# A change to a kernel

A Trainium2 kernel in Tile for eight cores. Each change is traced through the code before it is run; then its result is given, and at the end why.

## The inputs

From the reference program:

~~~python
D_MODEL = 1024
BATCH = 1
SEQ = 256
DEPTH = 2
D_MIX = D_MODEL
HG_HEADS = 4
HG_WIDTH = D_MIX // 4
HG_HEAD_DIM = HG_WIDTH // HG_HEADS
HG_KEY_DIM = 64
HG_CHUNK = 16
LRU_WIDTH = D_MIX // 4
LRU_BLOCKS = 4
LRU_BLOCK_DIM = LRU_WIDTH // LRU_BLOCKS
CONV_WIDTH = 4
LRU_C = 8.0
DA_WIDTH = D_MIX - HG_WIDTH - LRU_WIDTH
DA_HEADS = 4
DA_HEAD_DIM = DA_WIDTH // (2 * DA_HEADS)
Q_BLOCK = 128
D_FF = 3584
N_EXPERTS = 8
TOP_K = 2
N_DENSE = (DEPTH + 1) // 2
N_MOE = DEPTH // 2
DN_ALPHA = (2.0 * DEPTH) ** 0.25
DN_BETA = (8.0 * DEPTH) ** -0.25
EPS = 1e-5
PROJ_SIZES = (HG_HEADS * HG_KEY_DIM, HG_HEADS * HG_KEY_DIM, HG_WIDTH, HG_WIDTH,
              LRU_WIDTH, LRU_WIDTH, DA_WIDTH, DA_WIDTH, DA_WIDTH)
PROJ_SPLITS = tuple(sum(PROJ_SIZES[:i + 1]) for i in range(len(PROJ_SIZES) - 1))
D_PROJ = sum(PROJ_SIZES)
kernel_name = 'hybrid_hgrn2_rglru_diffattn_moe_deepnorm'
~~~

The reference program's inputs, by name, type and shape, before any split over the cores:

~~~text
x: bfloat16 [1, 256, 1024]
w_in: bfloat16 [2, 1024, 3072]
w_out: bfloat16 [2, 1024, 1024]
hg_lb_logits: bfloat16 [2, 256]
hg_norm_g: bfloat16 [2, 256]
lru_conv_w: bfloat16 [2, 4, 256]
lru_conv_b: bfloat16 [2, 256]
lru_wa: bfloat16 [2, 4, 64, 64]
lru_ba: bfloat16 [2, 256]
lru_wx: bfloat16 [2, 4, 64, 64]
lru_bx: bfloat16 [2, 256]
lru_lambda: bfloat16 [2, 256]
da_lq1: bfloat16 [2, 64]
da_lk1: bfloat16 [2, 64]
da_lq2: bfloat16 [2, 64]
da_lk2: bfloat16 [2, 64]
da_norm_g: bfloat16 [2, 512]
ln1_g: bfloat16 [2, 1024]
ln1_b: bfloat16 [2, 1024]
ln2_g: bfloat16 [2, 1024]
ln2_b: bfloat16 [2, 1024]
ffn_wg: bfloat16 [1, 1024, 3584]
ffn_wu: bfloat16 [1, 1024, 3584]
ffn_wd: bfloat16 [1, 3584, 1024]
router_w: bfloat16 [1, 1024, 8]
moe_wg: bfloat16 [1, 8, 1024, 3584]
moe_wu: bfloat16 [1, 8, 1024, 3584]
moe_wd: bfloat16 [1, 8, 3584, 1024]
~~~

## The kernel

This version passes the check below. Parts that the changes do not touch are left out, as marked.

~~~python
import math
import ml_dtypes
import numpy as np
import concourse.bass as bass
from concourse import mybir
from concourse.dve_ops import TENSOR_MUL_SAT
BF = mybir.dt.bfloat16
F32 = mybir.dt.float32
ACT = mybir.ActivationFunctionType
ALU = mybir.AluOpType
AX = mybir.AxisListType
GROUPS = [list(range(8))]
ALPHA = float((2.0 * 2) ** 0.25)
EPS = 1e-5
EMAX = 2.0 ** 60
H4 = ("core_b", "hbm")
ALL8 = ("core_a", "core_b", "hbm")
def input_shard_spec():
    return {
        "hg_lb_logits": (None, H4),
        "hg_norm_g": (None, H4),
        "lru_conv_w": (None, None, H4),
# ... lines 23 to 36 left out
def _level_tables():
    u = np.arange(128)
    mats, masks = [], []
    for L in (64, 32, 16, 8, 4, 2, 1):
        A = np.zeros((128, 128), np.float32)
        M = np.zeros((128, 128), np.float32)
# ... lines 43 to 55 left out
def _const_tables():
    bf = ml_dtypes.bfloat16
    mats, masks, pre_q, pre_k = _level_tables()
    ident = np.eye(128, dtype=np.float32)
    upper = (np.arange(128)[:, None] < np.arange(128)[None, :]).astype(np.float32)
    iota = np.broadcast_to(np.arange(256, dtype=np.float32) - 256.0, (128, 256))
    q = np.arange(128)[:, None]
    k = np.arange(128)[None, :]
    causal = np.where(k <= q, 0.0, -1e30)
    keep = np.concatenate([ident, upper, iota, np.zeros((128, 128)), causal], axis=1)
    mix = np.concatenate(mats[:4] + [pre_k] + mats[4:] + [pre_q, masks[3], ident] + masks[4:], axis=1)
    return keep.astype(bf), mix.astype(bf)
def kernel(tc, ins, outs):
    nc = tc.nc
    out = outs[0]
    V, S, G, T = nc.vector, nc.scalar, nc.gpsimd, nc.tensor
# ... lines 72 to 79 left out
    ET = mybir.EngineType
    SYNC = mybir.DependencyInfo(mybir.DependencyClass.Sync, mybir.DependencyReason.DATA)
    from contextlib import ExitStack
    st = ExitStack()
    with st:
# ... lines 85 to 90 left out
        def ps(shape, dtype=F32, name="ps"):
            return psum_box[0].tile(shape, dtype, tag="ps", name=name)
        BLK = 14336
        OFF_FG, OFF_FU, OFF_FD, OFF_WO, OFF_WI, OFF_TBL = 0, 7168, 14336, 22528, 30720, 43008
        dmas = []
        gate = [None]
        def load(dst, src, lag=None):
            d = nc.sync.dma_start(out=dst, in_=src)
            if gate[0] is not None:
                tc.add_manual_dep(d.ins, gate[0].ins.name, SYNC, reason="exchange before bulk loads")
                gate[0] = None
            if lag and len(dmas) >= lag:
                tc.add_manual_dep(d.ins, dmas[-lag].ins.name, SYNC, reason="bounded queue")
            dmas.append(d)
            return d
        def w_in_tile(l):
            return wts.tile([128, 8, 704], BF, name=f"w_in{l}", offset=OFF_WI)
        def w_in_load(w, l, which, lag=None):
            src = ins["w_in"][l].rearrange("(k p) c -> p k c", p=128)
            plan = {
                "A": (64, 256 + 64 * hh + 1792 * role + 64 * rh, 128),
                "B": (192, 512 + 64 * hh + 1024 * role + 64 * rh, 128),
                "C": (384, 64 * hh + 2560 * role + 64 * rh, 128),
                "D": (576, 768 + 64 * hh + 256 * role, 64),
                "E": (640, 1280 + 64 * hh, 64),
            }
            for c in which:
                dst, off, n = plan[c]
                load(w[:, :, dst:dst + n], src[:, :, bass.ds(off, n)], lag)
        def w_in_dup(w, eng, dsts=(0, 512, 320)):
            for dst in dsts:
                eng.tensor_copy(w[:, :, dst:dst + 64], w[:, :, dst + 64:dst + 128])
        def w_out_load(l, lag=None):
            w = wts.tile([128, 2, 1024], BF, name=f"w_out{l}", offset=OFF_WO + 4096 * l)
            src = ins["w_out"][l]
            load(w[:, 0, :], src[bass.ds(64 * hh + 512 * role + 64 * rh, 128), :], lag)
            load(w[:, 1, :], src[bass.ds(64 * hh + 256, 128), :], lag)
            return w
        xin = moew.tile([128, 2, 1024], BF, name="xin", offset=7 * BLK)
        com = cst.tile([128, 768], BF, name="com")
        S.dma_start(out=com[:, 0:128], in_=keep_d[:, 0:128])
        load(xin[:, 0, :], ins["x"][0, 0:128, :])
        load(xin[:, 1, :], ins["x"][0, 128:256, :])
        mixt = wts.tile([128, 1792], BF, name="mixt", offset=OFF_TBL)
# ... lines 135 to 140 left out
        w_out = [w_out_load(0)]
        ident = com[:, 0:128]
        upper = com[:, 128:256]
        iota = com[:, 256:512]
# ... lines 145 to 148 left out
        ones64 = cst.tile([64, 64], BF, name="ones64")
        ones128 = cst.tile([128, 128], BF, name="ones128")
        ones1k = cst.tile([128, 128], BF, name="ones1k")
        onesb = cst.tile([128, 128], BF, name="onesb")
        zerob = cst.tile([128, 128], BF, name="zerob")
        onesf = cst.tile([128, 128], F32, name="onesf")
        epsc = cst.tile([128, 1], F32, name="epsc")
        rows = moew.tile([128, 128], BF, name="rows", offset=6 * BLK)
        rowl = moew.tile([128, 128], BF, name="rowl", offset=6 * BLK + 512)
# ... lines 158 to 166 left out
        lnq = cst.tile([128, 1], F32, name="lnq")
        V.memset(lnq[:], math.log(0.25))
        gwt = cst.tile([128, 2, 128], BF, name="gwt")
        V.memset(gwt[:], 0.0)
        gates_w = [gwt[:, l, :] for l in range(2)]
        lbl = moew.tile([128, 2, 64], BF, name="lbl", offset=6 * BLK + 256)
        rw = cst.tile([128, 8, 8], BF, name="rw")
# ... lines 174 to 176 left out
        q2.dma_start(out=rows[0:2, 0:64], in_=ins["lru_ba"][:, :])
        q2.dma_start(out=rows[0:2, 64:128], in_=ins["lru_bx"][:, :])
        q2.dma_start(out=rows[2:4, 0:64], in_=ins["lru_lambda"][:, :])
        q.dma_start(out=rows[42:44, 0:64], in_=ins["hg_lb_logits"][:, :])
        q.dma_start(out=gwt[0:64, :, 0:64], in_=ins["lru_wa"][:, 0].rearrange("l i j -> i l j"))
        q.dma_start(out=gwt[64:128, :, 64:128], in_=ins["lru_wx"][:, 0].rearrange("l i j -> i l j"))
        q2.dma_start(out=rows[4:6, :], in_=ins["da_norm_g"][:, :])
        q2.dma_start(out=rows[6:8, 0:64], in_=ins["hg_norm_g"][:, :])
        for i, n in enumerate(("da_lq1", "da_lk1", "da_lq2", "da_lk2")):
            q.dma_start(out=rows[8 + 2 * i:10 + 2 * i, 0:64], in_=ins[n][:, :])
        for i, n in enumerate(("ln1_g", "ln1_b", "ln2_g", "ln2_b")):
            q.dma_start(out=rowl[16 * i:16 * i + 16, :], in_=ins[n][:, :].rearrange("l (t c) -> (l t) c", c=128))
        q.dma_start(out=rw[:], in_=ins["router_w"][0].rearrange("(k p) e -> p k e", p=128))
        nc.gpsimd.dma_start(out=lbl[:], in_=ins["hg_lb_logits"][:, :].unsqueeze(0).broadcast_to([128, 2, 64]))
        ag = act.tile([128, 4, 8, 64], BF, name="ag")
        agq = [ag[:, i].rearrange("p s (k t) -> p s k t", k=2) for i in range(4)]
        def gathered(k):
            return agq[k // 2][:, :, k % 2, :]
        x2 = act.tile([128, 2, 8, 128], BF, name="x2")
        psum_cm = tc.psum_pool(name="psA", bufs=8)
        psum_box[0] = psum_cm.__enter__()
        def warm(n):
            pw_ = ps([128, 256], name="warm")
            for _ in range(n):
                T.matmul(pw_[:], onesb[:], filler[:], start=True, stop=True)
        filler = cst.tile([128, 256], BF, name="filler")
        V.memset(filler[:], 0.0)
        warm(3)
        for h in range(2):
            for g in range(2):
                pt = ps([128, 4, 128], BF, name="xT")
                for j in range(4):
                    kt = g * 4 + j
                    T.transpose(pt[:, j, :], xin[:, h, kt * 128:(kt + 1) * 128], ident)
                if g == 0:
                    V.tensor_copy(x2[:, h, 0:4, :], pt[:])
                else:
                    S.copy(x2[:, h, 4:8, :], pt[:])
        def split():
            for i in range(4):
                for h in range(2):
                    dst = x2[:, h, 2 * i:2 * i + 2].rearrange("p k (s t) -> p k s t", s=4)
                    src = agq[i][:, 4 * h:4 * h + 4].rearrange("p s k t -> p k s t")
                    if i < 3 and h == 1:
                        S.copy(dst, src)
                    else:
                        V.tensor_copy(dst, src)
        xo = act.tile([128, 256], F32, name="xo")
        V.tensor_copy(xo[:].rearrange("p (a k t) -> p a k t", a=1, k=8), x2[:, bass.ds(role, 1), :, bass.ds(hh * 32, 32)])
        warm(8)
        cols = cst.tile([128, 48], F32, name="cols")
        lnc = cst.tile([128, 64], F32, name="lnc")
        prm = cst.tile([128, 16], F32, name="prm")
        tl = cst.tile([128, 8], F32, name="tl")
        lb = cst.tile([128, 64], F32, name="lb")
        lp = cst.tile([128, 4], F32, name="lp")
        wdiag = [cst.tile([128, 4, 128], BF, name=f"wdiag{l}") for l in range(2)]
        def col(i, p0=0, p1=128):
            return cols[p0:p1, i:i + 1]
        def conv_diag(l):
            for j in range(4):
                V.tensor_scalar(wdiag[l][:, j, :], ident, col(32 + 4 * l + j), None, ALU.mult)
        def param_cols():
            V.tensor_copy(rows[32:44, 64:128], rows[32:44, 0:64])
            prow = ps([128, 128], BF, name="prow")
            T.transpose(prow[:], rows[:], ident)
            V.tensor_copy(cols[:], prow[:, 0:48])
        def params_rest():
            for l in range(2):
                li = 0.8 - 0.6 * math.exp(-0.3 * l)
                V.tensor_tensor(prm[:, 8 + l:9 + l], tl[:, 6 + l:7 + l], tl[:, 4 + l:5 + l], ALU.subtract)
                V.tensor_scalar(prm[:, 8 + l:9 + l], prm[:, 8 + l:9 + l], -li, None, ALU.add)
                V.tensor_scalar(prm[:, 10 + l:11 + l], cols[:, 4 + l:5 + l], 1.0 - li, None, ALU.mult)
        def late_params():
            prow = ps([128, 128], BF, name="prow")
            T.transpose(prow[:], rowl[:], ident)
            V.tensor_copy(lnc[:], prow[:, 0:64])
            V.tensor_tensor(tl[:, 2:3], cols[:, 43:44], cols[:, 42:43], ALU.subtract)
            V.tensor_tensor(lb[:], lbl[:, 0, :], lbl[:, 1, :], ALU.subtract)
            S.activation(tl[:, 2:3], tl[:, 2:3], ACT.Exp)
            S.activation(lb[:], lb[:], ACT.Exp)
            V.tensor_scalar(tl[:, 2:3], tl[:, 2:3], EMAX, None, ALU.min)
            S.activation(tl[:, 2:3], tl[:, 2:3], ACT.Ln, bias=1.0)
        def last_params():
            conv_diag(1)
            V.tensor_scalar(lb[:], lb[:], 1.0, EMAX, ALU.add, ALU.min)
            V.reciprocal(lb[:], lb[:])
            V.tensor_scalar(prm[:, 6:7], tl[:, 2:3], -1.0, None, ALU.mult)
        LAG = 4
        fgu = wts.tile([128, 8, 2, 448], BF, name="fgu", offset=OFF_FG)
        fgh = moew.tile([128, 8, 2, 64], BF, name="fgh", offset=6 * BLK + 2048)
        fwd = wts.tile([128, 4, 1024], BF, name="fwd", offset=OFF_FD)
        def load_ffn():
            for i, n in enumerate(("ffn_wg", "ffn_wu")):
                src = ins[n][0].rearrange("(k p) f -> p k f", p=128)
                for k2 in range(4):
                    load(fgu[:, 2 * k2:2 * k2 + 2, i, :], src[:, 2 * k2:2 * k2 + 2, :], LAG)
                G.tensor_copy(fgh[:, :, i, :], fgu[:, :, i, 0:64])
            src = ins["ffn_wd"][0]
            G.memset(fwd[0:64, 3, :], 0.0)
            load(fwd[64:128, 3, :], src[0:64, :], LAG)
            for c in range(3):
                load(fwd[:, c, :], src[64 + 128 * c:192 + 128 * c, :], LAG)
        mw = {}
        def moe_chunks():
            srcs = {}
            def place(i, kind, e):
                pool, b = (moew, i) if i < 8 else (wts, i - 8) if i < 10 else (moew, i - 10)
                if kind == "d":
                    mw[kind, e] = pool.tile([128, 7, 1024], BF, name=f"m{kind}{e}", offset=BLK * b)
                    srcs[kind] = ins["moe_wd"][0, e].rearrange("(c p) d -> p c d", p=128)
                else:
                    mw[kind, e] = pool.tile([128, 8, 896], BF, name=f"m{kind}{e}", offset=BLK * b)
                    srcs[kind] = ins["moe_wg" if kind == "g" else "moe_wu"][0, e].rearrange("(k p) f -> p k f", p=128)
                return mw[kind, e], srcs[kind]
            for i in range(9):
                t_, src = place(i, "gud"[i % 3], i // 3)
                for k in range(7 if i % 3 == 2 else 8):
                    load(t_[:, k, :], src[:, k, :], LAG)
                    yield
            for c in (slice(0, 384), slice(384, 896)):
                for i, kind in ((9, "g"), (10, "u")):
                    if c.start == 0:
                        place(i, kind, 3)
                    for k in range(0, 8, 2):
                        load(mw[kind, 3][:, k:k + 2, c], srcs[kind][:, k:k + 2, c], LAG)
                        yield
            t_, src = place(11, "d", 3)
            for g in range(4):
                c = slice(256 * g, 256 * g + 256)
                for k in (slice(0, 4), slice(4, 7)):
                    load(t_[:, k, c], src[:, k, c], LAG)
                    yield
        chunks = moe_chunks()
        def pump(n):
            for _ in range(n):
                next(chunks)
        def exchange(pieces, **how):
            n = len(pieces)
            with tc.collective(replica_groups=GROUPS, shared_outs=[d for d, _ in pieces], sems=n + 1) as cc:
                mine = cc.sems[n]
                incs = []
                for i, (dst, src) in enumerate(pieces):
                    incs.append(cc.remote_dma_broadcast_einops(dst, src, remote_sem=cc.sems[i], local_sem=mine, **how))
                    gate[0] = cc.last_trigger
                cc.wait_inc(mine, n * nc.gpsimd.remote_dma_broadcast_local_sem_inc,
                            acquire_for_writing=[s_ for _, s_ in pieces], block_collective=True)
                for i, (dst, _) in enumerate(pieces):
                    cc.wait_inc(cc.sems[i], incs[i], acquire=[dst])
        def a2a(dst, src):
            exchange([(dst[:, q], src[:, q]) for q in range(4)], rearrange="R p S c -> S p R c")
        def allgather(dst, srcs):
            exchange([(dst[:, i], srcs[i][:]) for i in range(4)], repeat="R p c -> S p R c")
        def new_psum(name, bufs=8):
            nonlocal psum_cm
            psum_cm.__exit__(None, None, None)
            psum_cm = tc.psum_pool(name=name, bufs=bufs)
            psum_box[0] = psum_cm.__enter__()
        def pack(send, quarter, src, eng):
            dst = send[:, quarter].rearrange("p s (k t) -> p k s t", k=2)
            s_ = src.rearrange("p k (s t) -> p k s t", s=8)
            if eng == 0:
                V.tensor_copy(dst, s_)
            elif eng == 1:
                S.copy(dst, s_)
            else:
                V.tensor_copy(dst[:, :, 0:4], s_[:, :, 0:4])
                S.copy(dst[:, :, 4:8], s_[:, :, 4:8])
        def mixer(l, pool, send):
            W = w_in[l]
            f_ = [pool.tile([128, 256], F32, name=f"f{i}") for i in range(7)]
            b_ = [pool.tile([128, n], BF, name=f"b{i}") for i, n in enumerate((1024, 1024, 1024, 256, 264, 256, 256, 128, 512))]
            OT = pool.tile([128, 256], BF, name="OT")
            OL = b_[2][:, 512:768]
            mx = pool.tile([128, 8], F32, name="mx")
            M = act.tile([128, 8, 256], BF, tag="recv", name="scr")[:].rearrange("p a b -> p (a b)")
            if l == 0:
                def mv(k):
                    return x2[:, :, k, :]
                def ov(ap):
                    return ap.rearrange("p (a t) -> p a t", a=2)
            else:
                def mv(k):
                    return gathered(k)
                def ov(ap):
                    return ap.rearrange("p (a t) -> p a t", a=8)
            def proj(name, c0, n):
                p_ = ps([n, 256], name=name)
                for k in range(8):
                    T.matmul(ov(p_[:]), W[:, k, c0:c0 + n], mv(k), start=(k == 0), stop=(k == 7))
                return p_
            def tokens(name, cols_of):
                p_ = ps([128, 2, 128], name=name)
                for h in range(2):
                    for k in range(8):
                        rhs = cols_of(k)
                        o_ = p_[:, h, :] if len(rhs.shape) == 2 else p_[:, h, :].rearrange("p (a c) -> p a c", a=2)
                        T.matmul(o_, x2[:, h, k, :], rhs, start=(k == 0), stop=(k == 7))
                return p_
            def project_out(parts):
                for g in range(4):
                    p_ = ps([128, 2, 256], name="pwo")
                    for j in range(2):
                        d = (2 * g + j) * 128
                        for n, (w, o) in enumerate(parts):
                            T.matmul(p_[:, j, :], w[:, d:d + 128], o, start=(n == 0), stop=(n == len(parts) - 1))
                    pack(send, g, p_[:], g % 2)
            with tc.If(pid < 4) as arm:
                ek, e1, eq, eg, gt, rs = (f_[i] for i in range(6))
                E, QE, KE = ([b_[i][:, 512 * b:512 * b + 512].rearrange("p (s t) -> p s t", s=4) for b in range(2)] for i in range(3))
                kk, nv, qq, sq = b_[3], b_[4], b_[5], b_[6]
                nl = nv[:, 0:128].rearrange("p (h c) -> p h c", h=2)
                vi = nv[:, 128:256].rearrange("p (h c) -> p h c", h=2)
# ... lines 390 to 467 left out
                for b in range(2):
                    V.tensor_tensor(Mb[b][:, 0:2, :], low[:, b], mk[:, 0:2, :], ALU.mult)
                    V.tensor_tensor(Mb[b][:, 2:5, :], lv[b][:, 0:3, :], mk[:, 2:5, :], ALU.mult)
                S.copy(Mc, cmb[:])
                S.copy(Mp[:], lv[1][:, 3, :])
                V.scalar_tensor_tensor(gt[0:64, :], pg[:], col(6 + l, 0, 64), eg[0:64, :], ALU.mult, ALU.mult)
                po = ps([64, 2, 128], name="po")
# ... lines 475 to 491 left out
            with arm.Else():
# ... lines 493 to 499 left out
                pk = proj("pk", 64, 128)
                S.copy(qk[:, 256:512], pk[:])
                pq = proj("pq", 192, 128)
                V.tensor_copy(qk[:, 0:256], pq[:])
# ... lines 504 to 506 left out
                for c in range(2):
                    r0, r1 = 64 * c, 64 * c + 64
                    T.matmul(sc[c][:, 0:128], ident, maskz[:, 128:256], start=True, stop=False)
                    T.matmul(sc[c][:, 0:128], qk[r0:r1, 0:128], qk[r0:r1, 256:384], start=False, stop=True)
                    T.matmul(sc[c][:, 128:384], ident, maskz, start=True, stop=False)
# ... lines 512 to 521 left out
                def softmax(c):
                    for b, (a0, a1) in enumerate(((0, 128), (128, 384))):
                        S.activation(pp[:, 384 * c + a0:384 * c + a1], sc[c][:, a0:a1], ACT.Exp, scale=0.125,
                                     bias=mx[:, 2 * c + b:2 * c + b + 1], accum_out=mx[:, 4 + 2 * c + b:5 + 2 * c + b])
                def row_max(c):
                    V.reduce_max(mx[:, 2 * c:2 * c + 1], sc[c][:, 0:128], axis=AX.X)
                    V.reduce_max(mx[:, 2 * c + 1:2 * c + 2], sc[c][:, 128:384], axis=AX.X)
                    V.tensor_scalar(mx[:, 2 * c:2 * c + 2], mx[:, 2 * c:2 * c + 2], -0.125, None, ALU.mult)
                def normalizer(c):
                    V.reciprocal(mx[:, 4 + 2 * c:6 + 2 * c], mx[:, 4 + 2 * c:6 + 2 * c])
                    for b in range(2):
                        rc = mx[:, 4 + 2 * c + b:5 + 2 * c + b]
                        if c == 0:
                            V.tensor_scalar(dgl[:, b, :], ident, rc, None, ALU.mult)
                        else:
                            V.tensor_scalar(dgl[:, 2 + b, :], ident, rc, prm[:, 8 + l:9 + l], ALU.mult, ALU.mult)
                pc = ps([128, 256], name="pc")
                if l == 0:
# ... lines 540 to 548 left out
                if l == 0:
                    S.activation(tl[:, 4:8], plam[:], ACT.Exp)
                plg = proj("plg", 640, 64)
                row_max(1)
                if l == 0:
# ... lines 554 to 557 left out
                T.matmul(pgt[:], gates_w[l], xc[:], start=True, stop=True)
                S.activation(gl[0:64, :], plg[:], ACT.Square)
                softmax(1)
                V.tensor_scalar(gl[0:64, :], gl[0:64, :], 0.044715, 1.0, ALU.mult, ALU.add)
                V.tensor_tensor(gl[0:64, :], plg[:], gl[0:64, :], ALU.mult)
                S.activation(sg[:], pgt[:], ACT.Tanh, scale=0.5, bias=prm[:, l:l + 1])
                S.activation(gl[0:64, :], gl[0:64, :], ACT.Tanh, scale=math.sqrt(2.0 / math.pi))
# ... lines 565 to 586 left out
                S.preload_act_table_set("natural_log_exp_and_others")
                V.scalar_tensor_tensor(ix[0:64, :], sg[64:128, :], 1.0, xc[64:128, :], ALU.add, ALU.mult)
                V.scalar_tensor_tensor(gl[0:64, :], gl[0:64, :], 1.0, plg[:], ALU.add, ALU.mult)
                S.activation(sd[:], pof, ACT.Square)
                S.activation(uu[0:64, :], uu[0:64, :], ACT.Ln, scale=-1.0)
# ... lines 592 to 595 left out
                warm(12)
                V.tensor_tensor_scan(hs[0:64, :], aa[0:64, :], uu[0:64, :], 0.0, ALU.mult, ALU.add)
                S.activation(rd[:], pm[:], ACT.Ln, bias=epsc[:])
                S.activation(rd[:], rd[:], ACT.Exp, scale=-0.5)
# ... lines 600 to 602 left out
        def residual(xo):
            xh = act.tile([128, 256], BF, tag="xh", name="xh")
            xl = act.tile([128, 256], BF, tag="xl", name="xl")
            V.tensor_scalar(xh[:], xo[:], ALPHA, None, ALU.mult)
            V.scalar_tensor_tensor(xl[:], xo[:], ALPHA, xh[:], ALU.mult, ALU.subtract)
            return xh, xl
        def reduce_ln(send, n, l, res_, waits, loads=None, last=False):
            recv = act.tile([128, 4, 8, 64], BF, tag="recv", name="recv")
# ... lines 611 to 615 left out
            for q, p_ in enumerate(quarters):
                T.matmul(p_[:], ident, xh[:, 64 * q:64 * q + 64], start=True, stop=False)
                T.matmul(p_[:], ident, xl[:, 64 * q:64 * q + 64], start=False, stop=False)
            warm(waits[0])
            yb = act.tile([128, 8, 2, 32], BF, tag="yb", name="yb")
            y = act.tile([128, 256], F32, tag="y", bufs=2, name="y")
            y3 = y[:].rearrange("p (k t) -> p k t", k=8)
            pst = ps([128, 64], name="pst")
            def stats(q):
                for k in (2 * q, 2 * q + 1):
                    T.matmul(pst[:], ones1k[:], yb[:, k, :, :].rearrange("p a t -> p (a t)"), start=(k == 0), stop=(k == 7))
            for q, p_ in enumerate(quarters):
                for r in range(8):
                    T.matmul(p_[:], ident, recv[:, q, r, :], start=False, stop=(r == 7))
                pq = p_[:].rearrange("p (k t) -> p k t", k=2)
                V.tensor_copy(yb[:, 2 * q:2 * q + 2, 0, :], pq)
                V.tensor_tensor(yb[:, 2 * q:2 * q + 2, 1, :], yb[:, 2 * q:2 * q + 2, 0, :], yb[:, 2 * q:2 * q + 2, 0, :], ALU.mult)
                S.copy(y3[:, 2 * q:2 * q + 2, :], pq)
                if q == 1:
                    warm(waits[1])
# ... lines 636 to 639 left out
            m2 = act.tile([128, 32], F32, tag="m2", bufs=2, name="m2")
            mean = act.tile([128, 32], F32, tag="mean", bufs=2, name="mean")
            bc = mean[:].unsqueeze(1).broadcast_to([128, 4, 32])
            V.tensor_copy(mean[:], pst[:, 0:32])
            V.tensor_tensor(m2[:], mean[:], mean[:], ALU.mult)
            V.tensor_tensor(y3[:, 0:4, :], y3[:, 0:4, :], bc, ALU.subtract)
            V.tensor_tensor(m2[:], pst[:, 32:64], m2[:], ALU.subtract)
            V.tensor_tensor(y3[:, 4:8, :], y3[:, 4:8, :], bc, ALU.subtract)
            V.tensor_scalar(m2[:], m2[:], 0.0, None, ALU.max)
            S.activation(m2[:], m2[:], ACT.Ln, bias=epsc[:])
            prs = ps([128, 32], name="prs")
            S.activation(prs[:], m2[:], ACT.Exp, scale=-0.5)
            gi = 32 * (n - 1) + 8 * l
            bi = gi + 16
            gb = lnc[:, gi:gi + 8].unsqueeze(2).broadcast_to([128, 8, 32])
            bb = lnc[:, bi:bi + 8].unsqueeze(2).broadcast_to([128, 8, 32])
            V.tensor_tensor(y3, y3, gb, ALU.mult)
            xn = [act.tile([128, 64], BF, tag=f"xn{i}", name=f"xn{i}") for i in range(4)]
            def scaled(q):
                k = slice(2 * q, 2 * q + 2)
                V.tensor_tensor(y3[:, k, :], y3[:, k, :], prs[:].unsqueeze(1).broadcast_to([128, 2, 32]), ALU.mult)
            def shifted(q):
                k = slice(2 * q, 2 * q + 2)
                V.tensor_tensor(xn[q][:].rearrange("p (k t) -> p k t", k=2), y3[:, k, :], bb[:, k, :], ALU.add)
            scaled(0)
            for q in range(1, 4):
                scaled(q)
                shifted(q - 1)
            shifted(3)
            if not last:
                V.tensor_tensor(y3, y3, bb, ALU.add)
            return xn, None if last else residual(y)
        def ffn(pool, send):
            def tile7(out_, w):
                for k in range(8):
                    T.matmul(out_.rearrange("p (s t) -> p s t", s=8), w(k), gathered(k), start=(k == 0), stop=(k == 7))
            h_ = [pool.tile([128, 256], BF, name=f"fh{c}") for c in range(4)]
            e = [pool.tile([128, 256], F32, name=f"fe{c}") for c in range(4)]
            V.memset(h_[3][0:64, :], 0.0)
            gu = ps([128, 256], name="gu")
            tile7(gu[:], lambda k: fgh[:, k].rearrange("p a c -> p (a c)"))
            S.activation(e[3][64:128, :], gu[0:64, :], ACT.Silu)
            V.tensor_tensor(h_[3][64:128, :], gu[64:128, :], e[3][64:128, :], ALU.mult)
            for c in range(3):
                gu = ps([128, 2, 256], name="gu")
                for i in range(2):
                    tile7(gu[:, i, :], lambda k: fgu[:, k, i, 64 + 128 * c:192 + 128 * c])
                S.activation(e[c][:], gu[:, 0, :], ACT.Silu)
                V.tensor_tensor(h_[c][:], gu[:, 1, :], e[c][:], ALU.mult)
            S.preload_act_table_set("natural_log_exp_and_others")
            for g in range(4):
                pdn = ps([128, 2, 256], name="pdn")
                for j in range(2):
                    d = (2 * g + j) * 128
                    for n, c in enumerate((3, 0, 1, 2)):
                        T.matmul(pdn[:, j, :], fwd[:, c, d:d + 128], h_[c][:], start=(n == 0), stop=(n == 3))
                pack(send, g, pdn[:], g % 2)
        def new_send():
            return act.tile([128, 4, 8, 64], BF, tag="send", name="send")
# ... lines 699 to 705 left out
        def first_window():
            pump(5)
            late_params()
        xn, xo = reduce_ln(send, 1, 0, xo, (5, 0), first_window)
        S.preload_act_table_set("silu_and_others")
        allgather(ag[:], xn)
        w_in_load(w_in[1], 1, "ABCDE", LAG)
        w_out.append(w_out_load(1, LAG))
        pump(6)
        send = new_send()
        with tc.sbuf_pool(name="ffn", bufs=1) as pool:
            last_params()
            ffn(pool, send)
        xn, xo = reduce_ln(send, 2, 0, xo, (1, 2), lambda: pump(5))
        allgather(ag[:], xn)
        S.preload_act_table_set("exp_and_others")
        w_in_dup(w_in[1], V)
        split()
        pump(22)
        send = new_send()
        with tc.sbuf_pool(name="mx1", bufs=1) as pool:
            mixer(1, pool, send)
        xn, xo = reduce_ln(send, 1, 1, xo, (4, 0), lambda: pump(5))
        S.preload_act_table_set("silu_and_others")
        allgather(ag[:], xn)
        pump(73 - 46)
        split()
        new_psum("psM", 4)
        with tc.sbuf_pool(name="moe", bufs=1) as pool, tc.psum_pool(name="psAcc", bufs=1) as psacc:
            plg = ps([128, 2, 8], name="plg")
            for h in range(2):
                for k in range(8):
                    T.matmul(plg[:, h, :], x2[:, h, k, :], rw[:, k, :], start=(k == 0), stop=(k == 7))
            warm(3)
            xt = act.tile([128, 2, 1024], BF, tag="recv", name="xt")
            m8 = pool.tile([128, 2, 8], F32, name="m8")
            for h in range(2):
                V.max(m8[:, h, :], plg[:, h, :])
            mine = plg[:, :, bass.ds(role * 4, 4)]
            selb = pool.tile([128, 2, 4], BF, name="selb")
            V.tensor_tensor(selb[:], mine, m8[:, :, 1:2].broadcast_to([128, 2, 4]), ALU.is_ge)
            lo = pool.tile([128, 2, 5], F32, name="lo")
            V.tensor_tensor(lo[:, :, 0:4], mine, m8[:, :, 0:1].broadcast_to([128, 2, 4]), ALU.subtract)
            V.tensor_tensor(lo[:, :, 4:5], m8[:, :, 1:2], m8[:, :, 0:1], ALU.subtract)
            ptx = []
            for h in range(2):
                ptx.append(ps([128, 1024], BF, name="ptx"))
                for k in range(8):
                    if h or k < 3:
                        T.transpose(ptx[h][:, 128 * k:128 * k + 128], x2[:, h, k, :], ident)
                if h == 0:
                    ppos = ps([128, 3, 4], name="ppos")
                    T.matmul(ppos[:, 2, :], onesb[:], selb[:, 0, :], start=True, stop=False)
                    T.matmul(ppos[:, 2, :], onesb[:], selb[:, 1, :], start=False, stop=True)
                    T.matmul(ppos[:, 0, :], upper, selb[:, 0, :], start=True, stop=True)
                    T.matmul(ppos[:, 1, :], onesb[:], selb[:, 0, :], start=True, stop=False)
                    T.matmul(ppos[:, 1, :], upper, selb[:, 1, :], start=False, stop=True)
                    for k in range(3, 8):
                        T.transpose(ptx[h][:, 128 * k:128 * k + 128], x2[:, h, k, :], ident)
            acc = [psacc.tile([128, 2, 256], F32, name=f"acc{g}") for g in range(4)]
            def acc_zero(g):
                T.matmul(acc[g][:].rearrange("p a t -> p (a t)"), zerob[:], com[:, 0:512], start=True, stop=False)
            acc_zero(0)
            acc_zero(1)
            cnt = pool.tile([128, 9], mybir.dt.int32, name="cnt")
            V.tensor_scalar(cnt[:, 0:4], ppos[:, 2, :], 1.0, None, ALU.max)
            pos = pool.tile([128, 2, 4], F32, name="pos")
            V.scalar_tensor_tensor(pos[:], selb[:], -256.0, ppos[:, 0:2, :], ALU.mult, ALU.add)
            S.copy(xt[:, 0, :], ptx[0][:])
            rT, rS, rV, offs = {}, {}, {}, {}
            def values(eng, i, n):
                return nc.values_load_multi_w_load_instructions(cnt[0:1, i:i + n], engines={eng.engine})[1]
            def within(v_, lo_, hi):
                return nc.s_assert_within(v_, lo_, hi)
            def set_shape(eng, out_, key, pat):
                s_ = eng.shape_register(len(out_))
                eng.move_shape([s_], [pat])
                out_[key] = s_
            dyn = [("A", 2), ("A", 3), ("B", 1)]
            engines = {"T": T, "S": S, "V": V}
            raw = {}
            def count(e, names):
                for k in names:
                    n = within(raw[k][e], 1, 256)
                    if k == "T":
                        set_shape(T, rT, ("n", e), [(1, n)])
                        yield
                        continue
                    out_ = rS if k == "S" else rV
                    set_shape(engines[k], out_, ("one", e), [(1, n)])
                    yield
                    set_shape(engines[k], out_, ("pair", e), [(256, 2), (1, n)])
                    yield
            def vector_registers():
# ... lines 800 to 812 left out
            def pe_registers():
# ... lines 814 to 821 left out
                for key, v_ in zip(dyn, vs):
                    n = within(v_, 1, 128)
                    for w in (1, 2):
                        set_shape(T, rT, (128 * w,) + key, [(1, n * w)])
                        yield
            def shp(ap, r_):
                return ap.shape_from_register(r_)
            steps, vsteps = pe_registers(), vector_registers()
            def step(n=1):
                for _ in range(n):
                    next(steps, None)
            def vstep(n=1):
                for _ in range(n):
                    next(vsteps, None)
            Ps = {}
            def onehot(e):
                Ps[e] = pool.tile([128, 2, 256], BF, tag="P", bufs=2, name="P")
                for h in range(2):
                    V.tensor_scalar(Ps[e][:, h, :], iota, pos[:, h, e:e + 1], None, ALU.is_equal)
# ... lines 841 to 843 left out
            for k in (0, 512):
                V.tensor_copy(xt[:, 1, k:k + 512], ptx[1][:, k:k + 512])
            for _ in count(0, "SV"):
                pass
            step(1)
            cw = pool.tile([128, 2, 1], F32, name="cw")
            csum = pool.tile([128, 4], F32, name="csum")
            nv = pool.tile([128, 2, 8], F32, name="nv")
            nm = pool.tile([128, 2, 8], F32, name="nm")
            vv = pool.tile([128, 2, 2, 2], F32, name="vv")
            eq = pool.tile([128, 2, 2, 3], F32, name="eq")
            wab = pool.tile([128, 2, 2], F32, name="wab")
            PW = pool.tile([128, 2, 768], BF, name="PW")
            PT = pool.tile([128, 6, 256], BF, name="PT")
            tmp = pool.tile([128, 256], BF, name="tmp")
            ebase = pool.tile([128, 2, 5], F32, name="ebase")
            G.memset(ebase[:], math.e)
            G.memset(nv[:], -4096.0)
            def dense():
                V.tensor_copy(csum[:], ppos[:, 2, :])
                V.scalar_tensor_tensor(nv[:, :, 0:3], selb[:, :, 0:3], 1024.0, ppos[:, 0:2, 0:3], ALU.mult, ALU.subtract)
                V.tensor_copy(cnt3[:], csum[:, 3:4])
                V.tensor_tensor_scan(csum[:], onesf[:, 0:4], csum[:], 0.0, ALU.mult, ALU.add)
                V.tensor_scalar(cnt[:, 4:6], csum[:, 0:2], 512.0, None, ALU.min)
                G.tensor_tensor(nv[:, :, 1:3], nv[:, :, 1:3], csum[:, 0:2].unsqueeze(1).broadcast_to([128, 2, 2]), ALU.subtract)
            cnt3 = pool.tile([128, 1], F32, name="cnt3")
            reach = pool.tile([128, 3], F32, name="reach")
            def places():
                for h in range(2):
                    V.max(nm[:, h, :], nv[:, h, :])
                for i in range(2):
                    G.tensor_scalar(vv[:, i], nm[:, :, 0:2], -1.0, 768.0 - 256.0 * i, ALU.mult, ALU.add)
                G.tensor_tensor(lo[:], ebase[:], lo[:], ALU.pow)
                G.tensor_scalar(cw[:], lo[:, :, 4:5], 1.0, None, ALU.add)
                V.reciprocal(cw[:], cw[:])
                G.tensor_tensor(lo[:, :, 0:4], lo[:, :, 0:4], cw[:].broadcast_to([128, 2, 4]), ALU.mult)
                V.tensor_tensor(eq[:], nv[:, :, 0:3].unsqueeze(1).broadcast_to([128, 2, 2, 3]),
                                nm[:, :, 0:2].rearrange("p h i -> p i h").unsqueeze(3).broadcast_to([128, 2, 2, 3]), ALU.is_equal)
                for i in range(2):
                    G.tensor_tensor(eq[:, i], eq[:, i], lo[:, :, 0:3], ALU.mult)
                    G.tensor_tensor(wab[:, :, i:i + 1], eq[:, i, :, 0:1], eq[:, i, :, 1:2], ALU.add)
                    G.tensor_tensor(wab[:, :, i:i + 1], wab[:, :, i:i + 1], eq[:, i, :, 2:3], ALU.add)
                for i in range(3):
                    G.tensor_scalar(reach[:, i:i + 1], csum[:, 2:3] if i < 2 else cnt3[:], 128.0 * (i + 2 if i < 2 else 1), 127.0, ALU.is_gt, ALU.mult)
                G.tensor_scalar(cnt[:, 6:9], reach[:], 1.0, None, ALU.add)
                for i in (0, 2, 1):
                    for h in range(2):
                        weighted(i, h)
            def weighted(i, h):
                dst = PW[:, h, 256 * i:256 * i + 256]
                if i == 2:
                    G.tensor_scalar(dst, iota, pos[:, h, 3:4], lo[:, h, 3:4], ALU.is_equal, ALU.mult)
                else:
                    G.tensor_scalar(dst, iota, vv[:, i, h, 0:1], wab[:, h, 0:1], ALU.is_equal, ALU.mult)
                    G.tensor_scalar(tmp[:], iota, vv[:, i, h, 1:2], wab[:, h, 1:2], ALU.is_equal, ALU.mult)
                    G.tensor_tensor(dst, dst, tmp[:], ALU.add)
            def slot_major(i):
                ppt = ps([128, 2, 256], BF, name="ppt")
                for s_ in range(2):
                    for h in range(2):
                        d = 256 * i + 128 * s_
                        T.transpose(ppt[:, s_, 128 * h:128 * h + 128], PW[:, h, d:d + 128], ident)
                V.tensor_copy(PT[:, 2 * i:2 * i + 2, :], ppt[:])
            yA = wts.tile([128, 8, 768], BF, name="yA", offset=OFF_WI)
            yB = x2[:].rearrange("p a k t -> p (a k t)").rearrange("p (d s) -> p d s", d=8)
            hm = wts.tile([128, 7, 256], BF, name="hm", offset=OFF_TBL)
            G.memset(yA[:, :, 0:512], 0.0)
            xgs = [act.tile([128, 8, 256], BF, tag="send", name="xgA"), wts.tile([128, 8, 256], BF, name="xgB", offset=OFF_TBL + 3584)]
# ... lines 912 to 917 left out
            def gather(e, groups=range(4)):
                P = Ps[e]
# ... lines 920 to 932 left out
            def up_gate(e, extra, fs=range(7)):
                xg = xgs[e % 2]
                for f in fs:
# ... lines 936 to 940 left out
                    sl = pool.tile([128, 256], F32, tag="sl", bufs=3, name="sl")
# ... lines 942 to 948 left out
            def down(e, gs=range(4)):
                for g in gs:
# ... lines 951 to 958 left out
                    else:
                        S.activation(shp(dst, rS["pair", e]), shp(p_[:], rS["pair", e]), ACT.Copy)
                    if e < 3 and g % 2:
                        k = slice(2 * g - 2, 2 * g + 2)
                        V.tensor_copy(yA[:, k, bass.ds(offs[e], 256) if e else slice(0, 256)], yB[:, k, :])
            def slots(src, part, tile, gs=(0, 1)):
                dst = ysl[part, tile]
                n_ = 8 // len(gs) if len(gs) > 1 else 2
                c = slice(128 * tile, 128 * tile + 128)
                for g in gs:
                    o = dst[:, 128 * n_ * g:128 * n_ * (g + 1)]
                    if (part, tile) not in dyn:
                        p0 = ps([128, 128 * n_], BF, name="ptr")
                        for d in range(n_):
                            T.transpose(p0[:, 128 * d:128 * d + 128], src[:, n_ * g + d, c], ident)
                        if g and n_ == 4:
                            S.copy(o, p0[:])
                        else:
                            V.tensor_copy(o, p0[:])
# ... lines 978 to 980 left out
                    for d in range(n_):
                        T.matmul(shp(p1[:, d, :], n), src[:, n_ * g + d, c], shp(ident, n), start=True, stop=True)
                    o4 = o.rearrange("p (j t) -> p j t", j=n_)
                    n = rS["nt" if n_ == 4 else "nt2", part, tile]
                    S.activation(shp(o4, n), shp(p1[:], n), ACT.Copy)
            def scatter(part, tile, g, last=False):
                i = tile + (4 if part == "B" else 0)
                for j in range(2):
                    d = 128 * (2 * g + j)
                    w = ysl[part, tile][:, d:d + 128]
                    if (part, tile) not in dyn:
                        T.matmul(acc[g][:, j, :], w, PT[:, i, :], start=False, stop=False)
                    else:
                        n = rT[256, part, tile]
                        T.matmul(shp(acc[g][:, j, :], n), w, shp(PT[:, i, :], n), start=False, stop=last and j == 1)
            gather(0)
            acc_zero(2)
# ... lines 998 to 1028 left out
            def slots_b(g):
                slots(yB, "B", 0, (g,))
                slots(yB, "B", 1, (g,))
            def finish(g):
                scatter("B", 0, g)
                scatter("B", 1, g, last=True)
                pack(send, g, acc[g][:], 2)
# ... lines 1036 to 1040 left out
            down(3, (3,))
            slots_b(2)
            finish(1)
            slots_b(3)
            finish(2)
            finish(3)
            S.preload_act_table_set("natural_log_exp_and_others")
        new_psum("psZ", 8)
        xn, _ = reduce_ln(send, 2, 1, xo, (3, 0), last=True)
        res = moew.tile([32, 4, 8, 256], BF, name="res", offset=2 * BLK)
        fin = []
        for i in range(4):
            fin.append(moew.tile([32, 256], BF, name=f"fin{i}", offset=BLK + 512 * i))
            pfin = ps([32, 256], BF, name="pfin")
            for k in range(2):
                T.transpose(pfin[:, 128 * k:128 * k + 128], xn[i][:, 32 * k:32 * k + 32], ident)
            if i % 2:
                S.copy(fin[i][:], pfin[:])
            else:
                V.tensor_copy(fin[i][:], pfin[:])
        allgather(res[:], fin)
        rows_out = out[0].rearrange("(r p) (i c) -> i p r c", p=32, i=4)
        for i in range(4):
            (nc.sync, nc.scalar)[i % 2].dma_start(out=rows_out[i], in_=res[:, i])
        psum_cm.__exit__(None, None, None)
~~~

## The check

Each version is built for the chip and then run in the instruction-level simulator with its race detector on. The run must end, and the outputs must be finite and agree with the reference within bounds. A version can fail by a data race, a semaphore race, a deadlock, NaN or inf, wrong values, a read of memory that it has not written, or a refusal by the build. The simulator fills memory that was never written with NaN and refuses most reads of bytes that still belong to an earlier tile. Tile gives a tile its slot at its first write; tiles of one tag take their slots in the order in which the code first writes them, while other ready work may be reordered; a deadlock over slots is found when the kernel is built.

## Change 1, to the kernel above

~~~diff
--- before.py
+++ after.py
@@ -735,7 +735,7 @@
             plg = ps([128, 2, 8], name="plg")
             for h in range(2):
                 for k in range(8):
-                    T.matmul(plg[:, h, :], x2[:, h, k, :], rw[:, k, :], start=(k == 0), stop=(k == 7))
+                    T.matmul(plg[:, h, :], gathered(k)[:, 4 * h:4 * h + 4, :], rw[:, k, :], start=(k == 0), stop=(k == 7))
             warm(3)
             xt = act.tile([128, 2, 1024], BF, tag="recv", name="xt")
             m8 = pool.tile([128, 2, 8], F32, name="m8")
~~~

### Trace

1. There is one hunk, in the router block after `new_psum("psM", 4)`. The stationary operand of the sixteen `plg` matmuls changes from `x2[:, h, k, :]`, shape [128, 128], to `gathered(k)[:, 4 * h:4 * h + 4, :]`. The output `plg[:, h, :]`, the moving operand `rw[:, k, :]` and the start and stop flags stay. No tag, pool, semaphore or tile is added. The buffer read moves from `x2` to `ag`.

2. Shape and addresses. `ag` is [128, 4, 8, 64] BF. `agq[i]` is `ag[:, i]` viewed as `p s k t` with k=2, so t has 32 elements. `gathered(k)` is `agq[k // 2][:, :, k % 2, :]`, which is [128, 8, 32] with steps 64 and 1. The slice gives [128, 4, 32].
   - h=0, k=0: quarter 0, sources 0 to 3, offsets 0..31, 64..95, 128..159, 192..223.
   - h=0, k=5: quarter 2, base 1024, offset 32 within each source.
   - h=1, k=7: quarter 3, base 1536, sources 4 to 7, offset 32, last element 1536 + 7*64 + 63 = 2047.
   The tile has 2048 elements per partition, so nothing leaves it.

3. Are the tokens in the same order? `split` writes `x2[:, h, 2 * i:2 * i + 2]` as `p k (s t) -> p k s t` with s=4, from `agq[i][:, 4 * h:4 * h + 4]` as `p s k t -> p k s t`. Hence `x2[p, h, 2i+kk, 32s+t]` equals `agq[i][p, 4h+s, kk, t]`. For k=5, i=2 and kk=1, which is `gathered(5)[p, 4h+s, t]`. Walking the new operand with s outer and t inner gives column 32s+t. Both buffers are BF and the copy rounds nothing. The router logits are the same numbers, in the same accumulation order over k.

4. Is `ag` filled before the read? `allgather(ag[:], xn)` precedes the block, and `exchange` closes with `cc.wait_inc(cc.sems[i], incs[i], acquire=[dst])` for each of the four quarters `dst[:, i]`. The matmuls for k=0..7 read quarters 0..3, all four acquired. Tile derives reader dependencies from those accesses. `ffn` and the layer 1 `proj` read `gathered(k)` on the tensor engine after an earlier gather of this kind, so the acquire form serves that engine.

5. Can a later write reach `ag` during these reads? The remaining printed exchanges are the `a2a` inside `reduce_ln`, partly left out, whose destination by its tile is `recv`, and `allgather(res[:], fin)`. Neither writes `ag`. `xt` takes the `recv` tag, `xgA` the `send` tag, and `yB` aliases `x2`. The first writes to `yB` lose a set of earlier readers, yet the transposes into `ptx` still read `x2` and carry their own dependencies.

6. Does the lost wait on `split` matter to anything else? The matmuls previously followed the copies into `x2`. Now they may run beside those copies: two readers of `ag`, which is no hazard. `plg` is still the first tile written in `psM`, followed by the `warm` tile, then `ptx[0]` and `ppos`; the order for the tag over four slots is unchanged. `V.max(m8...)` still waits for the `plg` matmuls.

7. PSUM. The two groups h=0 and h=1 share one bank, each opening with start at k=0 and running to k=7 before the other opens. The second start clears bits after the first group is complete, and data stay. This is unchanged.

8. Is a stationary operand with two free dims legal? Contraction is 128 partitions on dim 0, and the free count is 4*32 = 128, matching the 128 output partitions. The Trainium skill's SBUF page describes an operand as a start address plus step and count pairs, each later dim an element step along the partition; steps 64 and 1 fit 16 bits, and bf16 alignment holds. Against this, the printed stationary operands are flat: `fgh[:, k].rearrange("p a c -> p (a c)")` flattens one, and `ov` reshapes outputs to match a three-dim moving operand. For the stationary side no printed line shows a refusal, and the tensor engine page names no single-step rule for a plain weight load. The residual risk is a builder check on this rank.

9. Weighing. Values, bounds, acquisition and slots close. The riskiest access is the strided [128, 4, 32] weight read of `ag`; its contents are closed by `cc.wait_inc(cc.sems[i], incs[i], acquire=[dst])` and its order by the rearrange in `split`. The forecast is a pass, with a build refusal over the operand shape as the main alternative.

Verdict before the run: it passes the check (chance of passing: 64 in 100).

### Result

The version was refused by the build.

~~~text
AssertionError: matmul: the stationary operand (lhsT) lowers to [[2048, 128], [64, 4], [1, 32]], which must be a [K, M] pattern with exactly one free dimension (got 3 dims including the partition dim); slice or rearrange lhsT so its free dims merge (the compiler back end: "RHS AP can only have one free dimension")
~~~

## Trying a fix

Step 8 named this risk, a builder check on the stationary rank. `[2048, 128]` is `ag`'s row over 128 partitions; `[64, 4]` and `[1, 32]` are the sources and tokens of `gathered(k)[:, 4 * h:4 * h + 4, :]`. Since 4 sources of 32 elements stand 64 apart, they cannot merge.

~~~diff
--- before.py
+++ after.py
@@ -733,8 +733,14 @@
         new_psum("psM", 4)
         with tc.sbuf_pool(name="moe", bufs=1) as pool, tc.psum_pool(name="psAcc", bufs=1) as psacc:
+            plt_ = ps([8, 256], name="plt")
+            for k in range(8):
+                T.matmul(plt_[:].rearrange("p (s t) -> p s t", s=8), rw[:, k, :], gathered(k), start=(k == 0), stop=(k == 7))
+            lt = act.tile([128, 2, 256], BF, tag="yb", name="lt")
+            V.tensor_copy(lt[0:8, 0, :], plt_[:])
+            V.tensor_tensor(lt[0:8, 1, :], plt_[:], lt[0:8, 0, :], ALU.subtract)
             plg = ps([128, 2, 8], name="plg")
             for h in range(2):
-                for k in range(8):
-                    T.matmul(plg[:, h, :], gathered(k)[:, 4 * h:4 * h + 4, :], rw[:, k, :], start=(k == 0), stop=(k == 7))
+                for n in range(2):
+                    T.matmul(plg[:, h, :], lt[0:8, n, 128 * h:128 * h + 128], ident[0:8, 0:8], start=(n == 0), stop=(n == 1))
             warm(3)
             xt = act.tile([128, 2, 1024], BF, tag="recv", name="xt")
~~~

Both stationary operands now have one free dimension, and `gathered(k)` moves as in `tile7`. The high and low BF parts restore token-major logits to about 16 bits. `lt` takes 1024 bytes of the existing `yb` slot, so no space is added. The extra `ps` tile is free after two vector reads, before `ppos` needs a fourth-next slot. Remaining risks are a near tie for second place and contraction over only 8 partitions. Chance of passing: 85 in 100.

The patched version passed the check.

The run confirms that the build accepts both new stationary operands and that the result stays within bounds; the patched version was not run on a chip. The patch cures the fault: `rw[:, k, :]` is loaded and `gathered(k)` streams, so the router still reads `ag`. It gives up bit-identical logits, kept as a high and a low BF part, and makes `plg` wait for two vector instructions. No other printed stationary operand needs mending.

## Why change 1 failed

The deciding rule comes from the message: a stationary operand must have exactly one free dimension. Two free dims with counts above 1 merge only if the outer step equals inner count times inner step, and here 32 * 1 = 32, not the source step. Before the change, `x2[:, h, k, :]` was a single run of 128, and `gathered(k)` was only ever the moving operand. The build refusal leaves no program.

The trace in hindsight. Step 8 went wrong. It had the steps 64 and 1 and the counts 4 and 32, named a builder check on rank as a risk, then let "4*32 = 128, matching the 128 output partitions" and the SBUF page's general operand form carry the pass. It never tested whether the two dims merge.

The printed code pointed to the rule. `proj` passes `gathered(k)` only as the moving operand, and so does `tile7`, whose one weight with two free dims, `fgh[:, k]`, is flattened by `rearrange("p a c -> p (a c)")`; there 64 * 1 = 64 equals the outer step, so the dims merge. `tokens` and the old router matmul take `x2[:, h, k, :]`, and `split()` copies `ag` into that form before they run on gathered data. Step 3 showed this copy to be a pure reordering, which is a hint, though not a proof, that some reader could not use the original layout.

Step 9 repeats the error. The offsets of step 2, the token order of step 3 and the acquisition in step 4 hold. The patched version relies on all three, with the whole view `gathered(k)`, eight sources with the same steps, on the moving side.

To carry over. When a matmul's stationary operand (outside DoubleRow) is moved to another view, multiply the inner count by the inner step and compare it with the next step: unless the free dims merge into one, the build refuses it, even though a view with the same steps is accepted as the moving operand.
